# A change to a kernel

A Trainium2 kernel in raw Bass. Each change is traced through the code before it is run; then its result is given, and at the end why.

## The inputs

From the reference program:

~~~python
D_MODEL = 1024
BATCH = 1
SEQ = 512
DEPTH = 2
CHUNK = 64
Q_BLOCK = 128
DSA_Q_BLOCK = 64
ROPE_THETA = 10000.0
HEAD_DIM = 64
LN_EPS = 1e-5
DIFF_HEADS = 4
DIFF_V_DIM = 2 * HEAD_DIM
DSA_HEADS = 8
IDX_HEADS = 4
DSA_TOPK_MAX = 256
IDX_W_SCALE = (IDX_HEADS * HEAD_DIM) ** -0.5
FOX_HEADS = 8
N_BRANCH = 3
BRANCH_WIDTH = 512
N_EXPERTS = 32
N_GROUPS = 4
EXPERTS_PER_GROUP = N_EXPERTS // N_GROUPS
TOP_K = 2
D_EXPERT = 512
MOE_BLOCK = 128
DEEPNORM_ALPHA = (2 * DEPTH) ** 0.25
DEEPNORM_BETA = (8 * DEPTH) ** -0.25
DIFF_QK_WIDTH = DIFF_HEADS * 2 * HEAD_DIM
DIFF_V_WIDTH = DIFF_HEADS * DIFF_V_DIM
DSA_WIDTH = DSA_HEADS * HEAD_DIM
IDX_Q_WIDTH = IDX_HEADS * HEAD_DIM
FOX_WIDTH = FOX_HEADS * HEAD_DIM
IN_SPLITS = (DIFF_QK_WIDTH, DIFF_QK_WIDTH, DIFF_V_WIDTH,
             DSA_WIDTH, DSA_WIDTH, DSA_WIDTH,
             IDX_Q_WIDTH, HEAD_DIM, IDX_HEADS,
             FOX_WIDTH, FOX_WIDTH, FOX_WIDTH, FOX_HEADS,
             N_BRANCH * D_MODEL)
def setup_inputs(seed: int = 0) -> dict:
    key = jax.random.key(seed)
    ks = jax.random.split(key, 20)
    def nrm(k, shape, scale):
        return jax.random.normal(k, shape, jnp.float32) * scale
    x = nrm(ks[0], (BATCH, SEQ, D_MODEL), 1.0)
    offset = jax.random.randint(ks[1], (BATCH, 1), 0, SEQ, dtype=jnp.int32)
    positions = offset + jnp.arange(SEQ, dtype=jnp.int32)[None, :]
    return {
        'x': x,
        'positions': positions,
        'ln_in_g': 1.0 + nrm(ks[2], (D_MODEL,), 0.02),
        'ln_in_b': nrm(ks[3], (D_MODEL,), 0.02),
        'w_in': nrm(ks[4], (DEPTH, D_MODEL, IN_WIDTH), D_MODEL ** -0.5),
        'b_forget': 3.0 + nrm(ks[5], (DEPTH, FOX_HEADS), 0.5),
        'diff_lam': nrm(ks[6], (DEPTH, 4, HEAD_DIM), 0.1),
        'diff_norm_g': 1.0 + nrm(ks[7], (DEPTH, DIFF_V_DIM), 0.02),
        'w_br': nrm(ks[8], (DEPTH, N_BRANCH, BRANCH_WIDTH, D_MODEL),
                    BRANCH_WIDTH ** -0.5 * DEEPNORM_BETA),
        'w_o': nrm(ks[9], (DEPTH, D_MODEL, D_MODEL), D_MODEL ** -0.5 * DEEPNORM_BETA),
        'ln1_g': 1.0 + nrm(ks[10], (DEPTH, D_MODEL), 0.02),
        'ln1_b': nrm(ks[11], (DEPTH, D_MODEL), 0.02),
        'w_router': nrm(ks[12], (D_MODEL, N_EXPERTS), D_MODEL ** -0.5),
        'b_router': nrm(ks[13], (N_EXPERTS,), 0.01),
        'w_gate': nrm(ks[14], (DEPTH, N_EXPERTS, D_MODEL, D_EXPERT), D_MODEL ** -0.5),
        'w_up': nrm(ks[15], (DEPTH, N_EXPERTS, D_MODEL, D_EXPERT), D_MODEL ** -0.5),
        'w_down': nrm(ks[16], (DEPTH, N_EXPERTS, D_EXPERT, D_MODEL),
                      D_EXPERT ** -0.5 * DEEPNORM_BETA),
        'ln2_g': 1.0 + nrm(ks[17], (DEPTH, D_MODEL), 0.02),
        'ln2_b': nrm(ks[18], (DEPTH, D_MODEL), 0.02),
    }
def setup_inputs(seed=0):
    import zlib
    import numpy as np
    out = dict(_drawn_inputs(seed))
    spreads = {}
    factors = {'diff_norm_g': 3.552}
    for name, (base, spread) in spreads.items():
        noise = np.random.default_rng([zlib.crc32(name.encode()), seed]).standard_normal(out[name].shape)
        drawn = base * np.exp(spread * noise) if base else spread * noise
        out[name] = __import__('jax').numpy.asarray(drawn.astype(out[name].dtype))
    for name, factor in factors.items():
        out[name] = (out[name] * factor).astype(out[name].dtype)
    return out
~~~

## The kernel

This version passes the check below. Parts that the changes do not touch are left out, as marked.

~~~python
import math
from contextlib import ExitStack
import numpy as np
import concourse.bass as bass
from concourse import mybir
ALU = mybir.AluOpType
ACT = mybir.ActivationFunctionType
AX = mybir.AxisListType
F32 = mybir.dt.float32
BF16 = mybir.dt.bfloat16
I32 = mybir.dt.int32
F32R = mybir.dt.float32r
U32 = mybir.dt.uint32
P = 128
T = 512
NT = T // P
D = 1024
KD = D // P
# ... lines 19 to 27 left out
NEXP = 32
# ... lines 29 to 32 left out
BW = 512
KB = BW // P
# ... lines 35 to 38 left out
BRANCHES = ("f", "d", "s")
WBR = dict(d=0, s=1, f=2)
PAIRS = 4
NSTEP = PAIRS * NT
Q_ORDER = (0, 3, 1, 2)
CAP = 64
NOV = (2 * T - 1) // CAP
OVQ = (T - 1) // CAP
NBLK = NEXP + NOV
EPT = 4
NTURN = NEXP // EPT
RING = 4
MRING = 3
XRING = RING + 2
PIECE = 4096
# ... lines 54 to 60 left out
    def __init__(self, book, name, sem, turns=NTURN):
        self.book, self.sem, self.turns = book, sem, turns
# ... lines 63 to 66 left out
    def tick(self, key=None, by=1):
        s = self.book.scope
        self.n[s] += by
        if key is not None:
            self.marks[key] = (s, self.n[s])
        return by
# ... lines 73 to 86 left out
    def at(self, key, l=0, i=NTURN - 1):
        s, n = self.marks.get(key, ("pre", 0))
        return self.value(s, n, l, i)
# ... lines 90 to 105 left out
def trunk(nc, book, ins, out):
# ... lines 107 to 112 left out
    with ExitStack() as ctx:
        def sb(name, shape, dt=F32):
            return ctx.enter_context(nc.sbuf_tensor(name, shape, dt))
        def signal(name, turns=NTURN):
            return Signal(book, name, ctx.enter_context(nc.semaphore(name)), turns)
        ps = ctx.enter_context(nc.psum_tensor("ps", [P, 8, 512], F32))
        bank = [Bank(book, b, ps[:, b, :], ctx.enter_context(nc.semaphore(f"bank{b}_full")),
                     ctx.enter_context(nc.semaphore(f"bank{b}_read"))) for b in range(8)]
        h = sb("h", [P, NT, D])
        with nc.sbuf_tensor("xslot", [P, XRING - RING, PIECE], F32) as xslot:
            pass
        hT_hi, hT_lo = sb("hT_hi", [P, KD, T], F32R), sb("hT_lo", [P, KD, T], F32R)
# ... lines 125 to 131 left out
        c0 = 2 * P + 2 * NEXP
        inv_freq, sign_half, m_half = cf[:, c0:c0 + 1], cf[:, c0 + 1:c0 + 2], cf[:, c0 + 2:c0 + 3]
        pick = cb[0:CROWS, 5 * P:5 * P + 8]
        identb, chunk_mask, causal_mask, tri, ones = (cb[:, i * P:(i + 1) * P] for i in range(5))
        zeros = sb("zeros", [P, NEXP])
        WRW = KD * NEXP + P - NEXP
        wr_hi, wr_lo = sb("wr_hi", [P, WRW], F32R), sb("wr_lo", [P, WRW], F32R)
        br = sb("br", [P, NEXP])
        b_f = sb("b_f", [P, 1])
        lamw = sb("lamw", [P, 8])
        laminit = sb("laminit", [P, 2])
        norm_g = sb("norm_g", [P, P])
        iw = sb("iw", [P, NT, IDX_H])
        small = sb("small", [P, 36])
# ... lines 146 to 151 stand in the diff
        v = scr[:, 4096:6144].rearrange("p (b t) -> p b t", t=T)
        yT = scr[:, 6144:10240].rearrange("p (b t) -> p b t", t=T)
        iqT = scr[:, 6144:7168].rearrange("p (b t) -> p b t", t=T)
        ikT = scr[:, 7168:7680]
        oT = scr[:, 10240:12288].rearrange("p (b t) -> p b t", t=T)
        pbuf = scr[:, 12288:14336].rearrange("p (n j k) -> p n j k", n=2, j=2)
# ... lines 158 to 164 stand in the diff
        ffx, ffe = scr[0:8, 15360:15872], scr[0:8, 15872:16384]
        lamv = scr[:, 7680:7936].rearrange("p (a d) -> p a d", d=HD)
        score3 = sb("score3", [P, T])
        score = {1: scr[:, 7936:8192], 2: scr[:, 9216:9600], 3: score3[:, :]}
        zero_row = scr[:, 8192:9216]
        cT, c_rest = scr[0:8, 10240:10752], scr[0:8, 10752:11264]
        c_part = scr[0:8, 11264:11520].bitcast(BF16)
        c_parts = scr[0:CROWS, 9728:9984].bitcast(BF16)
# ... lines 173 to 178 stand in the diff
        got = [[scr[:, 6144 + (2 * t + k) * 1024:6144 + (2 * t + k + 1) * 1024] for k in range(2)] for t in range(NT)]
        xT = [scr[:, 10240 + n * KD * C:10240 + (n + 1) * KD * C].rearrange("p (k c) -> p k c", c=C) for n in range(2)]
        act_g = [scr[C:2 * C, 11264 + n * DE:11264 + (n + 1) * DE] for n in range(2)]
        hid = [scr[C:2 * C, 12288 + n * DE:12288 + (n + 1) * DE] for n in range(2)]
        hidT = [scr[:, 13312 + n * FE * C:13312 + (n + 1) * FE * C].rearrange("p (k c) -> p k c", c=C) for n in range(2)]
        RT = 14336
        affT = scr[0:NEXP, 12288:12800]
        iwT = scr[0:IDX_H, 5120:5632]
        aff = scr[:, RT:RT + 128].rearrange("p (t e) -> p t e", e=NEXP)
        sel = scr[:, RT + 128:RT + 256].rearrange("p (t e) -> p t e", e=NEXP)
# ... lines 189 to 223 left out
        idle = ctx.enter_context(nc.semaphore("idle"))
# ... lines 225 to 245 left out
        roped = signal("roped")
        ffe_ready = signal("ffe_ready")
        ffl_ready = signal("ffl_ready")
        lam_prod = signal("lam_prod")
        lam_exp = signal("lam_exp")
        cum_ready = signal("cum_ready")
        keep_ready = signal("keep_ready")
        max_ready = signal("max_ready")
        p_ready = signal("p_ready")
        ssq_ready = signal("ssq_ready")
# ... lines 256 to 261 stand in the diff
        scattered = signal("scattered")
        xin_land = [signal(f"xin_land{n}") for n in range(2)]
        y_stored = [signal(f"y_stored{n}") for n in range(2)]
        ysb_free = [signal(f"ysb_free{n}") for n in range(2)]
        got_land = [signal(f"got_land{t}") for t in range(NT)]
        got_used = signal("got_used")
        h_scaled = signal("h_scaled")
        sched_ready = signal("sched_ready")
        silu_ready = signal("silu_ready")
        over_w = signal("over_w")
        over_x = signal("over_x")
# ... lines 273 to 279 left out
        over_y = signal("over_y")
        over_ye = signal("over_ye")
        over_st = signal("over_st")
        pieces = ["idx"]
        for b in BRANCHES:
            pieces += [b + "q", b + "k", b + "v", b + "g0", b + "g1", b + "br"]
        pieces += ["wo0", "wo1"]
        in_slot = {name: n % MRING for n, name in enumerate(pieces)}
        slots = [ring[:, s, :] for s in range(RING)]
        slots += [xslot[:, s, :] for s in range(XRING - RING)]
        def cols(slot, k0=KD):
# ... lines 291 to 300 stand in the diff
                return w[:, 2 * q:2 * q + 2, :]
            return w[:, :, q * P:(q + 1) * P]
        def unit_part(part, name, q):
            k, c = raw_unit(name, q).shape[1:]
            return part[:, unit_no[name, q] % 2, 0:k * c].rearrange("p (k c) -> p k c", c=c)
        def unit_end(name, q):
            if name == "idx":
# ... lines 308 to 313 stand in the diff
        def wait_unit_used(eng, name, q, l):
            key = unit_end(name, q)
            if key is None:
                eng.wait_ge(unit_used.sem, unit_used.at((name, q), l))
            else:
# ... lines 319 to 326 stand in the diff
            return (5, 7)[n % 2] if br == "d" else 7
        def pt_bank(br, j):
            return 4 if br == "d" else 4 + j
        def width(t):
            return (t + 1) * P
        def tile_of(n):
            return Q_ORDER[n % NT]
        def tok(t):
            return slice(t * P, (t + 1) * P)
        with nc.Block() as block:
            def over_load(sp, one, j, b):
# ... lines 338 to 364 left out
            def _(sp):
# ... lines 366 to 378 left out
                with sp.Fori(0, DEPTH) as l:
# ... lines 380 to 385 left out
                    def released(name):
                        if name in last_reader:
                            multiplied(last_reader[name])
# ... lines 389 to 391 left out
                    for n, name in enumerate(pieces):
                        s = in_slot[name]
# ... lines 394 to 403 left out
                        if n >= MRING:
                            released(pieces[n - MRING])
# ... lines 406 to 412 left out
                        elif name[1:] == "br":
                            parts = [(w_br[one, WBR[name[0]]].rearrange("o (k p) c -> p (o k) c", p=P), cols(s, KB))]
                        elif name[:2] == "wo":
                            r0 = int(name[2]) * BW
                            parts = [(w_o[one, r0:r0 + BW, :].rearrange("o (k p) c -> p (o k) c", p=P), cols(s, KB))]
                        else:
                            c = COL[name] if name in COL else COL["g"] + WBR[name[0]] * D + int(name[2]) * BW
                            parts = [(w_in[one, :, c:c + BW].rearrange("o (k p) c -> p (o k) c", p=P), cols(s))]
# ... lines 421 to 428 left out
                    for n in range(XRING):
                        if expert_slot(n // 3, n % 3) < MRING:
                            released([p_ for p_ in pieces if in_slot[p_] == expert_slot(n // 3, n % 3)][-1])
# ... lines 432 to 436 left out
                        expert_piece(n, ("first", n), slice(n // 3, n // 3 + 1))
# ... lines 438 to 444 left out
                    for n in range(3 * EPT - XRING):
# ... lines 446 to 448 left out
                        expert_piece(after, None, slice(e, e + 1))
# ... lines 450 to 454 left out
            def _(pe):
                mm = nc.tensor.matmul
                turn = {"pj": 0, "rope": 0}
                rope_src = {}
                def free(b, l=0, i=0):
                    pe.wait_ge(bank[b].read, bank[b].full.now(l, i))
                def filled(ins, b, key):
                    book.where[key] = b
                    ins.then_inc(bank[b].full.sem, bank[b].full.tick(key))
                def in_sbuf(b, key, l=0, i=NTURN - 1):
                    pe.wait_ge(bank[b].read, bank[b].full.at(key, l, i))
                def transpose_tile(key, t, l=0):
                    pe.wait_ge(h_ready.sem, h_ready.at((key, t), l))
                    for half in range(2):
                        b = 2 * (t % 2) + half
                        free(b, l)
# ... lines 471 to 478 left out
                def split_product(out, a, b, first, last):
                    mm(out, a[0], b[1], start=first, stop=False)
                    mm(out, a[1], b[0], start=False, stop=False)
                    return mm(out, a[0], b[0], start=False, stop=last)
                def unit(name, q, l):
                    pe.wait_ge(lo_ready.sem, lo_ready.at((name, q), l))
                    parts = [unit_part(part, name, q) for part in (w_hi, w_lo)]
                    return lambda k, c=slice(None): [part[:, k, c] for part in parts]
                def hT(k, c=slice(None)):
                    return hT_hi[:, k, c], hT_lo[:, k, c]
                def project(key, l, name, q, b=None):
# ... lines 490 to 492 left out
                    w = unit(name, q, l)
                    free(b, l)
                    for k in range(KD):
                        ins = split_product(bank[b].t, w(k), hT(k), k == 0, k == KD - 1)
                    filled(ins, b, key)
                def turn_halves(l, r):
                    b = 4 + r % 2
                    zb, zkey = rope_src[r]
                    in_sbuf(zb, zkey, l)
                    free(b, l)
                    filled(mm(bank[b].t, perm, z[r % 2], start=True, stop=True), b, ("rope", r))
# ... lines 504 to 512 left out
                def landed(name, l):
                    s = in_slot[name]
                    pe.wait_ge(land[s].sem, land[s].at(name, l))
                def index_logits(l):
                    roped_blocks(["iq0", "iq1", "ik"], l, "idx")
                    w = unit("idx", 3, l)
                    b = turn["pj"] % 4
                    turn["pj"] += 1
                    free(b, l)
                    for k in range(KD):
                        ins = split_product(bank[b].t[0:IDX_W - 352, :], w(k), hT(k), k == 0, k == KD - 1)
                    filled(ins, b, "iwff")
                    pe.wait_ge(roped.sem, roped.at("ik", l))
                    for t in range(1, NT):
                        if t == 2:
                            pe.wait_ge(iwT_ready.sem, iwT_ready.at("iwT", l))
                            alone(pe)
                            free(6, l)
# ... lines 531 to 535 left out
                        for hd in range(IDX_H):
                            free(hd, l)
                            rows = slice(HD * (hd % 2), HD * (hd % 2) + HD)
                            ins = mm(bank[hd].t[:, 0:width(t)], iqT[rows, hd // 2, tok(t)],
# ... lines 540 to 542 left out
                def queries_keys_values(br, l):
                    for what in "qk":
                        name = br + what
                        if br == "f":
                            for n in range(KB):
                                project((name, n), l, name, n)
                        else:
                            roped_blocks([(name, n) for n in range(KB)], l, name)
                    name = br + "v"
                    first = turn["pj"]
                    turn["pj"] += NT
                    for q in range(4):
                        w = unit(name, q, l)
                        for t in range(NT):
                            b = (first + t) % 4
                            if q == 0:
                                free(b, l)
                            for k in range(2):
                                ins = split_product(bank[b].t, hT(2 * q + k, tok(t)), w(k), q + k == 0, q + k == 4)
# ... lines 562 to 565 left out
                def attention(br, l):
                    if br == "f":
                        pe.wait_ge(cum_ready.sem, cum_ready.at("cum", l))
                    else:
                        pe.wait_ge(roped.sem, roped.at((br + "k", KB - 1), l))
                    if br == "s":
                        pe.wait_ge(keep_ready.sem, keep_ready.at("keep", l))
                    for t in range(NT):
                        in_sbuf(book.where[(br + "v", t)], (br + "v", t), l)
                    def scores(n):
# ... lines 576 to 578 left out
                        for j in range(2):
                            free(2 * (n % 2) + j, l)
                        for j in range(2):
                            rows = slice(HD * j, HD * j + HD)
                            mm(bank[2 * (n % 2) + j].t[:, 0:W], qT[rows, p, tok(t)], kT[rows, p, 0:W], start=True,
                               stop=part and br != "f")
                        for j in range(2):
                            b = 2 * (n % 2) + j
                            o = bank[b].t
                            if br == "f":
                                mm(o[:, 0:W], pick[:, 2 * p + j:2 * p + j + 1].to_broadcast([CROWS, P]), c_parts[:, 0:W], start=False, stop=True)
                            if not part:
                                ins = mm(o[:, 0:W], identb, keep[:, (t - 1) * T:(t - 1) * T + W], start=False,
                                         stop=True)
                            else:
                                ins = mm(o[:, t * P:W], identb, causal_mask if br == "f" else chunk_mask,
                                         start=False, stop=True, skip_group_check=True)
                            filled(ins, b, ("score", br, n, j))
                    def turn_probs(n):
                        t = tile_of(n)
                        pe.wait_ge(p_ready.sem, p_ready.at((br, n), l))
                        for j in range(1 if br == "d" else 2):
                            b = pt_bank(br, j)
                            free(b, l)
# ... lines 603 to 606 left out
                    def gate_half(n):
                        c, part = divmod(n, 2)
                        w = unit(br + "g" + str(c // 4), c % 4, l)
                        if part == 0:
                            free(6, l)
                        for k in range(part * KD // 2, (part + 1) * KD // 2):
                            ins = split_product(bank[6].t, w(k), hT(k), k == 0, k == KD - 1)
                        if part:
                            filled(ins, 6, ("g", br, c))
                    def values(n):
                        p, t = n // NT, tile_of(n)
                        b = o_bank(br, n)
                        free(b, l)
                        if br == "d":
                            in_sbuf(pt_bank(br, 0), ("pt", br, n, 0), l)
                            for k in range(t + 1):
                                ins = mm(bank[b].t[:, 0:P], ptb[:, n % 2, k * P:(k + 1) * P], v[:, k, tok(p)],
                                         start=(k == 0), stop=(k == t))
                        else:
                            for j in range(2):
                                in_sbuf(4 + j, ("pt", br, n, j), l)
                                for k in range(t + 1):
                                    ins = mm(bank[b].t[j * HD:(j + 1) * HD, 0:P],
# ... lines 630 to 633 left out
                    def turn_normed(n):
                        b = o_bank(br, n)
                        free(b, l)
                        filled(nc.tensor.transpose(bank[b].t[:, 0:P], onorm[n % 2], ident), b, ("on", n))
                    for n in range(NSTEP + 4):
                        if n < NSTEP:
                            scores(n)
                        if 2 <= n < NSTEP + 2:
                            turn_probs(n - 2)
                        if n < NSTEP:
                            gate_half(n)
                        if 3 <= n < NSTEP + 3:
                            values(n - 3)
# ... lines 647 to 663 stand in the diff
                    landed("wo1", l)
                    for t in range(NT):
                        for half in range(2):
                            b = 4 + (2 * t + half) % 4
                            free(b, l)
                            for k in range(KD):
                                w = cols(in_slot["wo0" if k < KB else "wo1"], KB)
                                ins = mm(bank[b].t, yT[:, k, tok(t)], w[:, k % KB, half * 512:(half + 1) * 512],
                                         start=(k == 0), stop=(k == KD - 1))
                            filled(ins, b, ("m", t, half))
# ... lines 674 to 676 left out
                def transposed(key, l):
                    for t in (NT - 2, NT - 1):
                        for half in range(2):
                            in_sbuf(2 * (t % 2) + half, (key, t, half), l)
                def route(l):
                    transposed("ln1", l)
                    free(4, l)
                    for k in range(KD):
                        ins = split_product(bank[4].t, [part[:, k * NEXP:k * NEXP + P] for part in (wr_hi, wr_lo)], hT(k),
                                            k == 0, k == KD - 1)
                    filled(ins, 4, "router")
                    in_sbuf(4, "router", l)
                    alone(pe)
                    free(6, l)
# ... lines 691 to 696 left out
                    free(5, l)
                    for t in range(NT + 1):
                        for u in range(min(t + 1, NT)):
                            ins = mm(bank[5].t[:, t * NEXP:(t + 1) * NEXP], tri if u == t else ones, both[:, u, :],
                                     start=(u == 0), stop=(u == min(t, NT - 1)))
                    filled(ins, 5, "rank")
                def turn_rows(n, b):
                    for k in range(KD):
# ... lines 705 to 707 left out
                def gate_up(n, slots, b):
                    wg, wu = cols(slots[0]), cols(slots[1])
                    for k in range(KD):
                        mm(bank[b].t[0:C, :], xT[n][:, k, :], wg[:, k, :], start=(k == 0), stop=(k == KD - 1))
                        ins = mm(bank[b].t[C:2 * C, :], xT[n][:, k, :], wu[:, k, :], start=(k == 0),
                                 stop=(k == KD - 1))
# ... lines 714 to 719 left out
                def down(n, s, b):
                    w = cols(s, FE)
                    for f in range(FE):
                        for half in range(2):
                            ins = mm(bank[b].t[half * C:(half + 1) * C, :], hidT[n][:, f, :],
                                     w[:, f, half * 512:(half + 1) * 512], start=(f == 0), stop=(f == FE - 1))
                    return ins
                def expert_rows(e, landed_at, l, i=0):
                    n = e % 2
                    pe.wait_ge(xin_land[n].sem, landed_at)
                    free(n, l, i)
                    alone(pe)
                    filled(turn_rows(n, n), n, ("x", e))
                def expert_turn(l, i):
                    def piece_landed(e, m):
                        s, n = expert_slot(e, m), 3 * e + m
                        pe.wait_ge(land[s].sem, land[s].at(("first", n % XRING), l) + i * land[s].total["pair"]
                                   + 16 * (n // XRING))
                        return s
                    for e in range(EPT):
                        n = e % 2
                        free(n, l, i)
                        slots = [piece_landed(e, m) for m in range(2)]
                        free(2 + 2 * n, l, i)
                        filled(gate_up(n, slots, 2 + 2 * n), 2 + 2 * n, ("gu", e))
                        expert_rows(e + 1, xin_land[(e + 1) % 2].start(l, i) + 16 * ((e + 1) // 2), l, i)
                        in_sbuf(2 + 2 * n, ("gu", e), l, i)
                        free(3 + 2 * n, l, i)
# ... lines 748 to 750 left out
                        free(6 + n, l, i)
                        in_sbuf(3 + 2 * n, ("ht", e), l, i)
# ... lines 753 to 775 left out
                with pe.Fori(0, DEPTH) as l:
# ... lines 777 to 780 left out
                    for br_ in BRANCHES:
                        queries_keys_values(br_, l)
                        attention(br_, l)
                        gated_output(br_, l)
# ... lines 785 to 797 left out
            def _(act):
                rope_n = [0]
                split = [0]
                def filled(b, key, l=0, i=NTURN - 1):
                    act.wait_ge(bank[b].full.sem, bank[b].full.at(key, l, i))
                def in_sbuf(b, key, l=0, i=NTURN - 1):
                    act.wait_ge(bank[b].read, bank[b].full.at(key, l, i))
                def copy(dst, b, src, scale=1.0):
                    nc.scalar.activation(dst, src, ACT.Copy, scale=scale).then_inc(bank[b].read, 1)
                def take_hT(key, l=0):
                    for t in range(NT):
                        for half in range(2):
                            b = 2 * (t % 2) + half
                            filled(b, (key, t, half), l)
                            nc.scalar.activation(hT_hi[:, 4 * half:4 * half + 4, tok(t)], bank[b].t.rearrange(
                                "p (k c) -> p k c", c=P), ACT.Copy).then_inc(hT_hi_ready.sem,
                                                                            hT_hi_ready.tick((key, t, half)))
                def split_to(last, l):
                    while split[0] <= unit_no[last]:
                        name, q = units[split[0]]
                        s = in_slot[name]
                        act.wait_ge(land[s].sem, land[s].at(name, l))
                        if split[0] >= 2:
                            wait_unit_used(act, *units[split[0] - 2], l)
                        nc.scalar.activation(unit_part(w_hi, name, q), raw_unit(name, q), ACT.Copy).then_inc(
                            hi_ready.sem, hi_ready.tick((name, q)))
                        split[0] += 1
# ... lines 825 to 832 left out
                def take_projections(br, l):
                    if br != "f":
                        for c in (KD - 2, KD - 1):
                            before = BRANCHES[BRANCHES.index(br) - 1]
                            in_sbuf(c % 4, ("br", before, c), l)
                    for what in "qk":
                        for n in range(KB):
                            key = (br + what, n)
                            split_to(units[unit_no[key] + 1], l)
                            sc = SCALE if what == "q" else 1.0
                            if br == "f":
                                b = book.where.get(key, 0)
                                filled(b, key, l)
                                copy((qT if what == "q" else kT)[:, n, :], b, bank[b].t, sc)
                            else:
                                take_z(key, l, sc)
                    split_to((br + "v", 3), l)
# ... lines 850 to 853 left out
                    split_to((br + "g0", 1), l)
                def attention(br, l):
                    first = unit_no[br + "g0", 0]
                    for n in range(NSTEP + 4):
                        if n < NSTEP:
# ... lines 859 to 868 left out
                        if 2 <= n < NSTEP + 2:
# ... lines 870 to 872 left out
                            if m >= 2:
                                filled(o_bank(br, m - 2), ("o", br, m - 2), l)
                            copy(ptb[:, m % 2, 0:width(tile_of(m))], b, bank[b].t[:, 0:width(tile_of(m))])
                        if n < NSTEP and n % 2:
                            filled(6, ("g", br, n // 2), l)
                            copy(gate[:, n // 2, :], 6, bank[6].t)
                        if 3 <= n < NSTEP + 3:
                            m = n - 3
                            b = o_bank(br, m)
                            filled(b, ("o", br, m), l)
                            if br == "d":
                                nc.scalar.activation(bank[b].t[:, P:2 * P], bank[b].t[:, 0:P], ACT.Square,
                                                     accum_out=ssq[m % 2]).then_inc(ssq_ready.sem, ssq_ready.tick(m))
                            else:
                                copy(oT[:, m // NT, tok(tile_of(m))], b, bank[b].t[:, 0:P])
                        if br == "d" and n >= 4:
                            m = n - 4
                            b = o_bank(br, m)
# ... lines 891 to 906 stand in the diff
                nc.scalar.activation(cos, z[1], ACT.Sin).then_inc(act_seq.sem, act_seq.tick("trig"))
                take_hT("ln0")
                act.wait_ge(const_land.sem, const_land.at("all"))
                nc.scalar.activation(wr_hi[:, 0:KD * NEXP], wr, ACT.Copy).then_inc(wr_hi_ready.sem, wr_hi_ready.tick("wr"))
                count_blocks(act)
                with act.Fori(0, DEPTH) as l:
                    book.scope = "layer"
                    rope_n[0] = 0
                    act.wait_ge(h_ready.sem, h_ready.start(l))
                    act.wait_ge(dve_seq.sem, dve_seq.at("trig"))
                    split[0] = 0
                    for n, key in enumerate(("iq0", "iq1", "ik")):
                        split_to(("idx", n + 1), l)
                        take_z(key, l)
                    split_to(("fq", 1), l)
# ... lines 922 to 936 left out
                    for br_ in BRANCHES:
                        take_projections(br_, l)
                        attention(br_, l)
                        gates(br_, l)
# ... lines 941 to 945 left out
                    nc.scalar.activation(h[:, :, :], h[:, :, :], ACT.Copy, scale=ALPHA).then_inc(
# ... lines 947 to 974 left out
            def _(dve):
# ... lines 976 to 980 left out
                def filled(b, key, l=0, i=NTURN - 1):
                    dve.wait_ge(bank[b].full.sem, bank[b].full.at(key, l, i))
                def in_sbuf(b, key, l=0, i=NTURN - 1):
                    dve.wait_ge(bank[b].read, bank[b].full.at(key, l, i))
                def split_to(last, l):
                    while split[0] <= unit_no[last]:
                        name, q = units[split[0]]
                        dve.wait_ge(hi_ready.sem, hi_ready.at((name, q), l))
                        V.tensor_tensor(unit_part(w_lo, name, q), raw_unit(name, q),
                                        unit_part(w_hi, name, q).bitcast(F32), ALU.subtract).then_inc(
                            lo_ready.sem, lo_ready.tick((name, q)))
                        split[0] += 1
                def take_hT(key, t, l):
                    for half in range(2):
                        b = 2 * (t % 2) + half
                        dst = slice(4 * half, 4 * half + 4), tok(t)
                        dve.wait_ge(hT_hi_ready.sem, hT_hi_ready.at((key, t, half), l))
                        V.tensor_tensor(hT_lo[:, dst[0], dst[1]], bank[b].t.rearrange("p (k c) -> p k c", c=P),
                                        hT_hi[:, dst[0], dst[1]].bitcast(F32), ALU.subtract).then_inc(bank[b].read, 1)
                def layer_norm(key, l, source):
# ... lines 1001 to 1009 left out
                    def normalise(t):
# ... lines 1011 to 1013 left out
                        link(V.scalar_tensor_tensor(h[:, t, :], h[:, t, :], moments[:, t, 0:1], ln_g,
                                                    ALU.subtract, ALU.mult), l)
# ... lines 1016 to 1025 left out
                def rope(r, key, src_key, dst, l):
                    zb = book.where.get(src_key, 0)
                    in_sbuf(zb, src_key, l)
# ... lines 1029 to 1033 left out
                    in_sbuf(b, ("rope", r), l)
# ... lines 1035 to 1037 left out
                def index_scores(l):
                    m = 0
                    for t in range(1, NT):
                        W = width(t)
                        for hd in range(IDX_H):
                            in_sbuf(hd, ("logit", t, hd), l)
# ... lines 1044 to 1052 left out
                def forget_sums(l):
                    in_sbuf(book.where.get("iwff", 0), "iwff", l)
# ... lines 1055 to 1057 left out
                    link(V.scalar_tensor_tensor(ffx, ffx, 0.0, ffe, ALU.min, ALU.subtract), l)
                    link(V.memset(c_parts, 0.0), l)
                    link(V.tensor_tensor_scan(cT, zeros[0:8, 0:1].to_broadcast([8, T]), ffx, 0.0, ALU.add, ALU.add), l)
                    rest = cT
                    for part in range(3):
                        link(V.tensor_copy(c_part, rest), l)
                        if part < 2:
                            link(V.tensor_tensor(c_rest, rest, c_part, ALU.subtract), l)
# ... lines 1066 to 1069 left out
                def pick_keys(l, n, last):
                    for m in range(n, last):
                        t, r = 1 + m // (TOPK // 8), m % (TOPK // 8)
                        alone(dve)
                        link(V.max(top8, score[t]), l)
                        alone(dve)
                        link(V.match_replace(score[t], top8, score[t], TAKEN), l)
                        if r == TOPK // 8 - 1:
                            V.tensor_scalar(keep[:, (t - 1) * T:(t - 1) * T + width(t)], score[t], 0.5 * TAKEN, NEG,
                                            ALU.is_gt, ALU.mult).then_inc(keep_ready.sem, keep_ready.tick("keep"))
                def lambdas(l):
                    dve.wait_ge(lam_exp.sem, lam_exp.at("lam", l))
                    link(V.tensor_tensor(lamw[:, 6:7], lamw[:, 5:6], lamw[:, 4:5], ALU.subtract), l)
                    V.tensor_tensor(neg_lam, lamw[:, 6:7], laminit[:, 0:1], ALU.subtract).then_inc(
                        dve_seq.sem, dve_seq.tick())
                    link(V.tensor_scalar(norm_g[:, :], norm_g[:, :], laminit[:, 1:2], None, ALU.mult), l)
                def attention(br, l):
                    first = unit_no[br + "g0", 0]
# ... lines 1088 to 1094 left out
                    def normalise(n):
# ... lines 1096 to 1099 left out
                        in_sbuf(b, ("score", br, n, 0), l)
                        in_sbuf(b + 1, ("score", br, n, 1), l)
# ... lines 1102 to 1111 left out
                    def take_probs(n):
                        W = width(tile_of(n))
                        filled(5, ("pt", br, n, 1), l)
                        if n >= 2:
                            filled(o_bank(br, n - 2), ("o", br, n - 2), l)
                        V.tensor_copy(ptb[:, n % 2, 512:512 + W], bank[5].t[:, 0:W]).then_inc(bank[5].read, 1)
                    def head_norm(n):
                        b = o_bank(br, n)
                        dve.wait_ge(rms_ready.sem, rms_ready.at(n, l))
                        filled(b, ("o", br, n), l)
                        V.scalar_tensor_tensor(onorm[n % 2], bank[b].t[:, 0:P], rms[n % 2], norm_g[:, :], ALU.mult,
                                               ALU.mult).then_inc(bank[b].read, 1)
                    for n in range(NSTEP + 3):
                        if n < NSTEP:
                            row_max(n)
                        if 1 <= n < NSTEP + 1:
                            normalise(n - 1)
                        if br != "d" and 2 <= n < NSTEP + 2:
                            take_probs(n - 2)
# ... lines 1131 to 1145 stand in the diff
                        V.tensor_tensor(dst, gate[:, c, :], bank[b].t, ALU.mult).then_inc(bank[b].read, 1)
                        in_sbuf(b, ("br", br, c), l)
                        if br != BRANCHES[0]:
# ... lines 1149 to 1156 stand in the diff
                            b = 4 + (2 * t + half) % 4
                            filled(b, ("m", t, half), l)
                            hh = h[:, t, half * 512:(half + 1) * 512]
                            V.scalar_tensor_tensor(hh, hh, ALPHA, bank[b].t, ALU.mult, ALU.add).then_inc(
                                bank[b].read, 1)
                            in_sbuf(b, ("m", t, half), l)
                    return source
                def route(l):
                    L = lambda ins: link(ins, l)
                    def N(ins):
# ... lines 1167 to 1170 left out
                    in_sbuf(6, "aff", l)
# ... lines 1172 to 1229 left out
                    in_sbuf(5, "rank", l)
# ... lines 1231 to 1237 left out
                    L(V.tensor_tensor(base, cum, ovc, ALU.subtract))
# ... lines 1239 to 1246 left out
                    L(V.tensor_tensor(r8a, r8a, eidf, ALU.subtract))
# ... lines 1248 to 1274 left out
                link(V.tensor_scalar(r2, r2, MAGIC, None, ALU.subtract))
# ... lines 1276 to 1287 left out
                V.tensor_tensor(wr_lo[:, 0:KD * NEXP], wr, wr_hi[:, 0:KD * NEXP].bitcast(F32), ALU.subtract).then_inc(
                    wr_ready.sem, wr_ready.tick("wr"))
                for part in (wr_hi, wr_lo):
                    V.memset(part[:, KD * NEXP:WRW].bitcast(F32), 0.0).then_inc(wr_ready.sem, wr_ready.tick("wr"))
# ... lines 1292 to 1295 left out
                with dve.Fori(0, DEPTH) as l:
                    book.scope = "layer"
                    split[0] = 0
                    for r, (key, dst) in enumerate((("iq0", iqT[:, 0, :]), ("iq1", iqT[:, 1, :]), ("ik", ikT))):
                        split_to(units[r + 2], l)
                        rope(r, key, key, dst, l)
                    split_to(("fq", 1), l)
# ... lines 1303 to 1308 left out
                        bank[b_iw].read, 1)
                    filled(6, "iw", l)
                    V.tensor_copy(iw[:, :, :], bank[6].t[:, 0:NT * IDX_H].rearrange("p (t c) -> p t c", c=IDX_H)).then_inc(
                        bank[6].read, 1)
                    in_sbuf(6, "iw", l)
                    index_scores(l)
                    dve.wait_ge(small_land.sem, small_land.at("all", l))
                    pairs = lamv[:, :, :].rearrange("p (a b) d -> p a b d", b=2)
                    link(V.tensor_tensor(pairs[:, :, 0, :], pairs[:, :, 0, :], pairs[:, :, 1, :], ALU.mult), l)
                    V.tensor_reduce(lamw[:, 2:4], pairs[:, :, 0, :], AX.X, ALU.add).then_inc(
                        lam_prod.sem, lam_prod.tick("lam"))
# ... lines 1320 to 1326 stand in the diff
                        if br_ != "f":
                            for what, dst in (("q", qT), ("k", kT)):
                                for n in range(KB):
# ... lines 1330 to 1335 stand in the diff
                    layer_norm("ln1", l, mixer_rows(l))
                    route(l)
                    def rows(e, i=0):
                        n = e % 2
                        filled(n, ("x", e), l, i)
                        V.tensor_copy(xT[n], bank[n].t.rearrange("p (k c) -> p k c", c=C)).then_inc(bank[n].read, 1)
                    rows(0)
                    with dve.Fori(0, NTURN) as i:
                        book.scope = "pair"
                        def hidden(e):
                            n = e % 2
# ... lines 1347 to 1377 left out
            def _(pool):
# ... lines 1379 to 1408 left out
                pool.wait_ge(land[MRING - 1].sem, land[MRING - 1].at(pieces[MRING - 1]))
# ... lines 1410 to 1421 left out
                with pool.Fori(0, DEPTH) as l:
                    book.scope = "layer"
                    for n in range(NSTEP):
# ... lines 1425 to 1432 left out
                    for n in (NSTEP - 2, NSTEP - 1):
                        b = o_bank("s", n)
# ... lines 1435 to 1452 left out
                    load_rows(l, 0, slice(0, C))
                    load_rows(l, 1, slice(C, 2 * C))
# ... lines 1455 to 1532 left out
def kernel(**inputs):
# ... lines 1534 to 1539 left out
    while True:
# ... lines 1541 to 1543 left out
        out = nc.dram_tensor("out", (1, T, D), F32, kind="ExternalOutput").ap()
# ... lines 1545 to 1549 left out
~~~

## The check

Each version is built for the chip and then run in the instruction-level simulator with its race detector on. The run must end, and the outputs must be finite and agree with the reference within bounds. A version can fail by a data race, a semaphore race, a deadlock, NaN or inf, wrong values, a read of memory that it has not written, or a refusal by the build. The simulator fills memory that was never written with NaN and refuses most reads of bytes that still belong to an earlier tile.

## Change 1, to the kernel above

~~~diff
--- before.py
+++ after.py
@@ -146,6 +146,10 @@
         stats = sb("stats", [P, NT, 2, 6])
         moments = sb("moments", [P, NT, 2])
         rstd = sb("rstd", [P, NT])
+        with ExitStack() as under:
+            under.enter_context(nc.sbuf_tensor("under_o", [P, 12288], F32))
+            o_hi = under.enter_context(nc.sbuf_tensor("o_hi", [P, KB, T], F32R))
+            o_lo = under.enter_context(nc.sbuf_tensor("o_lo", [P, KB, T], F32R))
         scr = sb("scr", [P, 18176])
         qT = scr[:, 0:2048].rearrange("p (b t) -> p b t", t=T)
         kT = scr[:, 2048:4096].rearrange("p (b t) -> p b t", t=T)
@@ -158,7 +162,6 @@
         z = [scr[:, 12288:12800], scr[:, 12800:13312]]
         r1, r2 = scr[:, 13312:13824], scr[:, 13824:14336]
         gate = ring[:, MRING, :].rearrange("p (c t) -> p c t", t=T)
-        prod = scr[:, 13312:13824]
         ptb = scr[:, 14336:16384].rearrange("p (n w) -> p n w", n=2)
         wr = scr[:, 14336:14336 + KD * NEXP]
         relu = [scr[:, 14336:14848], scr[:, 14848:15360]]
@@ -173,6 +176,7 @@
         keep = scr[:, 16384:17152].bitcast(BF16)
         cos, sin = scr[:, 17152:17664], scr[:, 17664:18176]
         onorm = [score3[:, 0:P], score3[:, P:2 * P]]
+        prod = score3[:, :]
         ln_g, ln_b = scr[:, 4096:5120], scr[:, 5120:6144]
         xin = [scr[0:C, 0:1024], scr[0:C, 1024:2048]]
         ysb = [scr[:, 2048 + n * 512:2560 + n * 512] for n in range(2)]
@@ -256,6 +260,8 @@
         rms_ready = signal("rms_ready")
         y_ready = signal("y_ready")
         gate_ready = signal("gate_ready")
+        o_hi_ready = signal("o_hi_ready")
+        o_lo_ready = signal("o_lo_ready")
         aff_ready = signal("aff_ready")
         hot_ready = signal("hot_ready")
         slot_ready = signal("slot_ready")
@@ -291,10 +297,12 @@
             return slots[slot].rearrange("p (k c) -> p k c", k=k0)
         IDX_W, IWT, FFT = 424, 32, 64
         idx_cols = ring[:, in_slot["idx"], 0:KD * IDX_W].rearrange("p (k c) -> p k c", c=IDX_W)
-        units = [(name, q) for name in pieces if name[1:] != "br" and name[:2] != "wo" for q in range(4)]
+        units = [(name, q) for name in pieces if name[:2] != "wo" for q in range(4)]
         unit_no = {unit: n for n, unit in enumerate(units)}
         def raw_unit(name, q):
             w = cols(in_slot[name])
+            if name[1:] == "br":
+                return cols(in_slot[name], KB)[:, :, q * 2 * P:(q + 1) * 2 * P]
             if name == "idx":
                 return idx_cols[:, :, q * P:(q + 1) * P] if q < 3 else idx_cols[:, :, 352:IDX_W]
             if name[1:] == "v":
@@ -308,6 +316,8 @@
                 return ("iq0", "iq1", "ik", "iwff")[q]
             if name[1:] == "v" and q < 3:
                 return None
+            if name[1:] == "br":
+                return ("br", name[0], 2 * q + 1)
             if name[1] == "g":
                 return ("g", name[0], 4 * int(name[2]) + q)
             return (name, q)
@@ -319,8 +329,6 @@
                 b = book.where.get(key, 0)
                 eng.wait_ge(bank[b].full.sem, bank[b].full.at(key, l))
         last_reader = {"wo0": ("m", NT - 1, 1), "wo1": ("m", NT - 1, 1)}
-        for b in BRANCHES:
-            last_reader[b + "br"] = ("br", b, KD - 1)
         def expert_slot(e, m):
             return (0, MRING, 1, 2, 4, 5)[(3 * e + m) % XRING]
         def o_bank(br, n):
@@ -647,17 +655,18 @@
                         if br == "d" and n >= 4:
                             turn_normed(n - 4)
                 def gated_output(br, l):
-                    for n in ((NSTEP - 2, NSTEP - 1) if br == "d" else (NSTEP - 1,)):
-                        b = o_bank(br, n)
-                        in_sbuf(b, ("on", n) if br == "d" else ("o", br, n), l)
-                    landed(br + "br", l)
-                    wb = cols(in_slot[br + "br"], KB)
-                    for c in range(KD):
-                        free(c % 4, l)
+                    for c0 in range(0, KD, 2):
+                        w = unit(br + "br", c0 // 2, l)
+                        for c in (c0, c0 + 1):
+                            free(c % 4, l)
                         for k in range(KB):
-                            ins = mm(bank[c % 4].t, wb[:, k, c * P:(c + 1) * P], oT[:, k, :], start=(k == 0),
-                                     stop=(k == KB - 1))
-                        filled(ins, c % 4, ("br", br, c))
+                            if c0 == 0:
+                                pe.wait_ge(o_lo_ready.sem, o_lo_ready.at((br, k), l))
+                            for c in (c0, c0 + 1):
+                                ins = split_product(bank[c % 4].t, w(k, slice((c - c0) * P, (c - c0 + 1) * P)),
+                                                    (o_hi[:, k, :], o_lo[:, k, :]), k == 0, k == KB - 1)
+                                if k == KB - 1:
+                                    filled(ins, c % 4, ("br", br, c))
                 def output(l):
                     pe.wait_ge(y_ready.sem, y_ready.at("y", l))
                     landed("wo0", l)
@@ -891,16 +900,22 @@
                             filled(b, ("on", m), l)
                             copy(oT[:, m // NT, tok(tile_of(m))], b, bank[b].t[:, 0:P])
                         if n < NSTEP and n % 2:
-                            split_to(units[first + min(n // 2 + 2, KD - 1)], l)
+                            split_to(units[first + n // 2 + 2], l)
                 def gates(br, l):
                     first = unit_no[br + "g0", 0]
+                    for k in range(KB):
+                        in_sbuf(o_bank(br, NT * k + NT - 1), ("on", NT * k + NT - 1) if br == "d" else
+                                ("o", br, NT * k + NT - 1), l)
+                        nc.scalar.activation(o_hi[:, k, :], oT[:, k, :], ACT.Copy).then_inc(
+                            o_hi_ready.sem, o_hi_ready.tick((br, k)))
+                    split_to(units[first + KD + 1], l)
                     in_sbuf(6, ("g", br, KD - 1), l)
                     alone(act)
                     for c in range(KD):
                         nc.scalar.activation(gate[:, c, :], gate[:, c, :], ACT.Sigmoid).then_inc(
                             gate_ready.sem, gate_ready.tick((br, c)))
-                        if c in (1, 3):
-                            split_to(units[min(first + KD + c // 2, len(units) - 1)], l)
+                        if c in (2, 4, 6, 7):
+                            split_to(units[min(first + KD + {2: 2, 4: 3, 6: 4, 7: 5}[c], len(units) - 1)], l)
                 book.scope = "pre"
                 act.wait_ge(angle_ready.sem, angle_ready.at("angles"))
                 nc.scalar.activation(sin, z[0], ACT.Sin).then_inc(act_seq.sem, act_seq.tick())
@@ -1131,15 +1146,20 @@
                         if br == "d" and n >= 3:
                             head_norm(n - 3)
                         if 2 <= n < NSTEP and n % 2 == 0:
-                            split_to(units[first + min(n // 2 + 1, KD - 1)], l)
+                            split_to(units[first + n // 2 + 1], l)
                 def gated_sum(br, l):
+                    for k in range(KB):
+                        dve.wait_ge(o_hi_ready.sem, o_hi_ready.at((br, k), l))
+                        V.tensor_tensor(o_lo[:, k, :], oT[:, k, :], o_hi[:, k, :].bitcast(F32), ALU.subtract).then_inc(
+                            o_lo_ready.sem, o_lo_ready.tick((br, k)))
+                    split_to(units[unit_no[br + "br", 1]], l)
                     if br == BRANCHES[0]:
                         dve.wait_ge(zero_land.sem, zero_land.at("all"))
                     first = unit_no[br + "g0", 0]
                     for c in range(KD):
                         b = c % 4
                         if br == "f":
-                            pick_keys(l, 32 + 2 * c, 34 + 2 * c)
+                            pick_keys(l, 24 + c, 25 + c)
                         dve.wait_ge(gate_ready.sem, gate_ready.at((br, c), l))
                         filled(b, ("br", br, c), l)
                         dst = yT[:, c, :] if br == BRANCHES[0] else prod
@@ -1149,8 +1169,8 @@
                             V.tensor_tensor(yT[:, c, :], yT[:, c, :], prod, ALU.add).then_inc(
                                 y_ready.sem, y_ready.tick("y"))
                             dve.wait_ge(y_ready.sem, y_ready.now(l))
-                        if c in (2, 4):
-                            split_to(units[min(first + KD + c // 2 - 1, len(units) - 1)], l)
+                        if c in (1, 3, 5, 7):
+                            split_to(units[min(first + KD + 2 + c // 2, len(units) - 1)], l)
                 def mixer_rows(l):
                     def source(t):
                         for half in range(2):
@@ -1320,7 +1340,7 @@
                     forget_sums(l)
                     lambdas(l)
                     for m in range(12):
-                        pick_keys(l, 8 * m // 3, 8 * (m + 1) // 3)
+                        pick_keys(l, 2 * m, 2 * m + 2)
                         split_to(units[unit_no["fq", 2] + m], l)
                     r = 3
                     for br_ in BRANCHES:
@@ -1330,6 +1350,9 @@
                                     split_to(units[unit_no[br_ + what, n] + 2], l)
                                     rope(r, (br_ + what, n), (br_ + what, n), dst[:, n, :], l)
                                     r += 1
+                                    if br_ == "d":
+                                        m = 32 + 2 * (KB * (what == "k") + n)
+                                        pick_keys(l, m, m + 2)
                             split_to((br_ + "g0", 1), l)
                         attention(br_, l)
                         gated_sum(br_, l)
~~~

### Trace

1. The hunks in diff order.
   - `o_hi`, `o_lo` (F32R, [P,4,512]) are allocated behind `under_o` in a nested ExitStack that closes before `scr`, so they overlay it.
   - `prod` moves from scr 13312:13824 to `score3`.
   - Signals `o_hi_ready` and `o_lo_ready` are added.
   - `units` now includes the "br" pieces; `raw_unit` and `unit_end` gain br arms.
   - `last_reader` loses its br entries.
   - PE `gated_output` uses split products over column pairs, banks c%4.
   - ACT `attention` drops a clamp; `gates` writes `o_hi` and splits more units.
   - DVE `attention` drops a clamp; `gated_sum` writes `o_lo`, calls `pick_keys(l, 24 + c, 25 + c)`, and changes its split schedule.
   - The pick loop before the branches now does 2 rounds per trip.
   - The d branch picks 2 rounds per rope.

2. Space. `under_o` takes 12288 floats, then `o_hi` covers scr columns 12288:14336 and `o_lo` 14336:16384. Since 16384 < 18176, both sit inside `scr`, and no growth follows. `o_hi` lies over `pbuf`, `z`, `r1`, `r2`; `o_lo` over `ptb`, `relu`, `ffx`, `ffe`.

3. Can ACT write `o_hi` while PE still reads `pbuf`? ACT leaves its attention loop only after taking `turn_probs(15)` output and passing `filled(b, ("o", br, m), l)` for m=15. PE fills in program order, and the Trainium skill's TensorE page says matmuls complete in program order. So both the `pbuf` and the `ptb` readers are done. DVE writes `o_lo` after `o_hi_ready`, which follows that ACT point. This place closes.

4. Can the next branch overwrite `o_hi` too early? ACT's `take_projections` waits `in_sbuf(c % 4, ("br", before, c), l)` for c=6 and 7, which DVE increments after PE filled the final products. DVE's `r1`/`r2` writes come after its own `filled(b, ("br", br, 7), l)`. The new operands are overwritten only after their last PE read.

5. Unit shapes. A br unit is `[:, :, q*256:(q+1)*256]` of a 4-deep view: 4×256 = 1024 floats. An ordinary unit is 8×128 = 1024. `unit_part` fits both. PE reads `w(k, slice((c - c0) * P, ...))` for k in 0..3, columns 0:128 and 128:256, which matches unit columns 2q and 2q+1. `unit_end` gives ("br", b, 2q+1), the last fill of that pair.

6. Split progress. ACT at n=15 splits first+9, which needs unit first+7 released, that is ("g", br, 7), filled by PE at n=15. That fill needs `lo_ready` of first+7, split by ACT at n=11 and DVE at n=12, and bank 6 read at n=13. ACT's wait therefore does not hold up its own producer. In `gates`, c=2 reaches first+10, needing ("br", br, 1); PE needs first+8, `o_lo_ready` and banks 0 and 1 free for this. DVE `split_to(units[unit_no[br + "br", 1]], l)` comes after `o_lo`, before the sums. At DVE c=1, unit first+10 waits on ACT's c=2 split, which waits on bank fills 0 and 1 only. No cycle appears. The release of br slots falls to lines 389 to 391, which are left out.

7. PE banks: c0=0 frees banks 0 and 1, fills 0 and 1; c0=4 frees bank 0 again after DVE read c=0. Each group starts with `k == 0` in its own bank, so the two open groups do not share a bank; the zero region per bank in the PSUM page of the Trainium skill is respected.

8. Pick schedule. The old schedule was rounds 0..31 in 12 trips, then 32..47 in f's `gated_sum`. 48 rounds over t=1..3 give TOPK//8 = 16: t=1 is 0..15, t=2 is 16..31, t=3 is 32..47. The new schedule is `pick_keys(l, 2 * m, 2 * m + 2)` for m 0..11, rounds 0..23; f's `gated_sum` takes 24..31; d's eight ropes take 32..47. Every round runs once.

9. Is `score3` safe with `prod`? In f, `dst` is `yT[:, c, :]`, so `prod` is unused. Round 47 ends before d's attention writes `onorm`, and d's `prod` comes after `turn_normed` fills are read. The t=3 scores survive until consumed.

10. Is the t=2 score also safe, given that its rounds now run inside f's `gated_sum`? `score[2]` is `scr[:, 9216:9600]`. `yT` is `scr[:, 6144:10240]` with 512 per block, so block 6 is 6144+3072 = 9216 to 9728. It covers `score[2]` completely.
   - c=0: round 24, then `yT` block 0 at 6144:6656. Harmless.
   - c=3: round 27, then 7680:8192, over `score[1]`, already finished at round 15.
   - c=6: round 30 on t=2, then `V.tensor_tensor(dst, gate[:, c, :], bank[b].t, ALU.mult)` writes 9216:9728. The score of t=2 is gone.
   - c=7: round 31, `V.max(top8, score[2])` reads gated branch output, and `match_replace` writes `TAKEN` over eight values per partition inside `yT` block 6. Since r = 15, `keep` for t=2 is then derived from those values.

11. What follows. `keep` columns 512:896 get `NEG` nearly everywhere, with zero only at eight positions ranked by gate output; the 120 keys taken earlier are lost. Branch s attends to the wrong keys for query tile 2. Also `yT` block 6 carries `TAKEN` in up to eight of the first 384 tokens of every partition; d and s add to it and `output` multiplies it by `w_o`. The old schedule had finished t=2 before f's sums, so only `score3`, outside `scr`, was live there.

12. Is it a race instead? All accesses are on DVE: the product increments `bank[b].read`, and `in_sbuf(b, ("br", br, c), l)` waits for it before round 31; the picks go through `link`. The overwrite is ordered. It is not an unwritten read either, as the bytes hold written data of the same tensor.

13. Does it become inf? The value of `TAKEN` is in lines left out. The products with `w_o` are scaled down, and a very large variance in the layer norm gives a tiny `rstd`; a variance overflow would need a `TAKEN` of extreme size. Finite damage is the firmer reading, with a non-finite value the alternative.

14. Forecast: the operand overlays, units and banks hold, but the overlap of `score[2]` with `yT` block 6 is met on every schedule in the f branch of each layer. Wrong values are expected, with NaN or inf as the lesser possibility.

Verdict before the run: it gives wrong values (chance of passing: 3 in 100).

### Result

The version produced NaN or inf.

~~~text
NonfiniteError: stats has 460 nonfinite elements, 29.947916666666668%
~~~

## Trying a fix

Step 10 found it: `pick_keys(l, 24 + c, 25 + c)` leaves round 31 behind the c=6 write to `yT` columns 9216:9728, over `score[2]`. The 460 of 1536 nonfinite `stats` elements likely are layer-norm variances overflowing from `TAKEN`. Rounds 24 to 31 must end before c=6.

~~~diff
--- before.py
+++ after.py
@@ -1159,6 +1159,6 @@
                     for c in range(KD):
                         b = c % 4
-                        if br == "f":
-                            pick_keys(l, 24 + c, 25 + c)
+                        if br == "f" and c < 4:
+                            pick_keys(l, 24 + 2 * c, 26 + 2 * c)
                         dve.wait_ge(gate_ready.sem, gate_ready.at((br, c), l))
                         filled(b, ("br", br, c), l)
~~~

Rounds 24 to 31 now run in pairs at c=0 to 3, while only `yT` blocks 0 to 2 have been written, up to column 7680. `keep` for t=2 is taken before block 3, and well before block 6. All 48 rounds still run once in the same order, so the counts and the space stay equal. The remaining risk is a left-out user of columns 9216:9600 during the f attention, or a hidden fault in the operand overlays or unit waits. Chance of passing: 84 in 100.

The patched version passed the check.

The patched version passed, so the overwrite of `score[2]` was the fault, and the patch cures it; it was not run on a chip. That the variances overflowed stays a likely reading. "Rounds 24 to 31 must end before c=6" is too strict: at c=6 `pick_keys` stands ahead of the product write. The patch gives up the even spread of one round per trip; c=4 to 7 now pick nothing.

## Why change 1 failed

The rule comes from the code's aliasing: a score tile must be finished before the `yT` block over its columns is written. `score[2]` is `scr[:, 9216:9600]`, inside `yT` block 6. Before the change the 12 trips ahead of the branches ran rounds 0 to 31, so only t=3 was still live in the sums of branch f, and `score3` lies outside `scr`. A chip would be harmed too: the overwrite is in DVE program order on the same bytes.

The trace in hindsight. The cause was reached in steps 10 and 11; the outcome was misjudged in step 13. It said "Finite damage is the firmer reading", assuming that `TAKEN` is modest although its value is in lines left out.

The printed `V.tensor_scalar` that writes `keep` compares `score[t]` with `0.5 * TAKEN` by `ALU.is_gt`. Anything above half of `TAKEN` counts as not taken, so half of `TAKEN` has to lie below every real score: a negative sentinel, and likely one of very large magnitude. `w_o` is drawn at scale 1024^-0.5 × 16^-0.25, about 0.016, which barely reduces such a value. Layer-norm statistics square it, and an fp32 square overflows from about 1.8e19. The exact value is not printed, so neither outcome was certain, but the step had no ground to rank finite damage first. Step 14 and the verdict repeat the same wrong ranking.

To carry over. When work on an aliased buffer is moved later into a loop, list the column range each trip writes, find the trip that reaches the buffer, and see that the buffer's last use comes before that write. When a sentinel then lands in live data, ask whether the next squared statistic overflows before forecasting finite wrong values.
